# A change to a kernel

A Trainium2 kernel in raw Bass. Each change is traced through the code before it is run; then its result is given, and at the end why.

## The inputs

From the reference program:

~~~python
D_MODEL = 1024
BATCH = 1
SEQ = 1024
DEPTH = 2
DEC_BATCH = 8
DEC_SEQ = 4
PAST_LEN = 1024
PAGE_SIZE = 128
MIX_WIDTH = D_MODEL
M_HEADS = 4
M_DV = (MIX_WIDTH // 2) // M_HEADS
M_DK = M_DV // 2
M_WIDTH = M_HEADS * M_DV
M_CHUNK = 64
GATE_CAP = 15.0
A_HEADS = 4
A_NOPE = 128
A_ROPE = 64
A_DV = (MIX_WIDTH - M_WIDTH) // A_HEADS
A_WIDTH = A_HEADS * A_DV
Q_RANK = 384
KV_RANK = 256
LAT_DIM = KV_RANK + A_ROPE
ROPE_THETA = 10000.0
Q_BLOCK = 128
D_FF = 2816
CONV_W = 3
PLE_DIM = 256
EPS = 1e-6
IN_SIZES = (M_HEADS * M_DK, M_HEADS * M_DK, M_WIDTH, M_WIDTH, M_HEADS, M_HEADS, Q_RANK, KV_RANK, A_ROPE)
kernel_name = 'hymba_mlstm_mla_convffn_step'
~~~

The reference program's inputs, by name, type and shape:

~~~text
x_prompt: float32 [1, 1024, 1024]
x_sample: float32 [8, 4, 1024]
p_prompt: float32 [2, 1, 1024, 256]
p_sample: float32 [2, 8, 4, 256]
cache_mla: float32 [2, 80, 128, 320]
state_mlstm_C: float32 [2, 8, 4, 64, 128]
state_mlstm_n: float32 [2, 8, 4, 64]
state_mlstm_m: float32 [2, 8, 4]
state_ffn_conv: float32 [2, 8, 2, 5632]
page_table: int32 [8, 8]
norm_mix: float32 [2, 1024]
w_in: float32 [2, 1024, 2248]
m_gate_bias: float32 [2, 2, 4]
m_norm: float32 [2, 4, 128]
mla_q_norm: float32 [2, 384]
mla_w_uq: float32 [2, 384, 768]
mla_kv_norm: float32 [2, 256]
mla_w_uk: float32 [2, 256, 4, 128]
mla_w_uv: float32 [2, 256, 4, 128]
w_out: float32 [2, 1024, 1024]
norm_ffn: float32 [2, 1024]
ffn_w_up: float32 [2, 1024, 5632]
ffn_conv: float32 [2, 3, 5632]
ffn_conv_b: float32 [2, 5632]
ffn_w_down: float32 [2, 2816, 1024]
ple_norm: float32 [2, 1024]
ple_w_gate: float32 [2, 1024, 1024]
ple_w_proj: float32 [2, 256, 1024]
final_norm: float32 [1024]
~~~

## The kernel

This version passes the check below. Parts that the changes do not touch are left out, as marked.

~~~python
import contextlib
from contextlib import ExitStack
import numpy as np
import concourse.bass as bass
from concourse import mybir
F32 = mybir.dt.float32
F32R = mybir.dt.float32r
I32 = mybir.dt.int32
ALU = mybir.AluOpType
ACT = mybir.ActivationFunctionType
AXX = mybir.AxisListType.X
P = 128
D_MODEL, SEQ, DEPTH = 1024, 1024, 2
DEC_BATCH, DEC_SEQ, PAGE, N_PAGES = 8, 4, 128, 8
M_HEADS, M_DK, M_DV = 4, 64, 128
A_HEADS, A_NOPE, A_ROPE, A_DV = 4, 128, 64, 128
Q_RANK, KV_RANK = 384, 256
D_FF, CONV_W, PLE_DIM = 2816, 3, 256
EPS, GATE_CAP, ROPE_THETA = 1e-6, 15.0, 10000.0
KX = D_MODEL // P
NS = DEC_BATCH * DEC_SEQ
NT = SEQ + NS
NC = 3
CH = NT // NC
TT = SEQ // P + 1
NTP = TT * P
JW = 2048
FT = D_FF // P
# ... lines 29 to 40 left out
V_MIX, V_FFN, V_PLE, V_MN, V_QN, V_KVN, V_GB = 0, 8, 16, 24, 28, 31, 33
V_CW = 35
V_CB = V_CW + 2 * FT * CONV_W
V_N = V_CB + 2 * FT
class Phase:
    def __init__(self, nc, names):
        self.nc, self.stack = nc, ExitStack()
        self.by_name = {}
        for name, count in names.items():
            got = [self.stack.enter_context(nc.semaphore(f"{name}_{i}")) for i in range(count)]
            self.by_name[name] = got if count > 1 else got[0]
        self.all = [s for g in self.by_name.values() for s in (g if isinstance(g, list) else [g])]
# ... lines 53 to 60 left out
def phase(nc, **names):
    ph = Phase(nc, names)
    with nc.Block() as block:
        yield ph, block
    ph.close()
class Chain:
    def __init__(self, eng, sem, base=0):
        self.eng, self.sem, self.base, self.n = eng, sem, base, 0
# ... lines 69 to 72 left out
RING = dict(stage_loaded=2, hi_made=1, lo_made=1)
class WeightRing:
    def __init__(self, nc, st, ph, name, slots=2):
        self.ph = ph
        self.stage = st.enter_context(nc.sbuf_tensor(f"{name}_weight_stage", [P, slots, JW], F32))
        self.parts = st.enter_context(nc.sbuf_tensor(f"{name}_weight_parts", [P, slots, 2, JW], F32R))
    def load(self, sp, j, src, width, slot=None, half=None, free=None):
        slot = j % 2 if slot is None else slot
        if free is None:
            free = j >= 2
        if free:
            sp.wait_ge(self.ph["lo_made"], j - 1)
        sp.dma_start(self.stage[:, slot, 0:width], src).then_inc(self.ph["stage_loaded"][slot], 16)
    def hi(self, act, j, width, used=None, slot=None, half=None, dst=None):
        slot = j % 2 if slot is None else slot
        half = j // 2 if half is None else half
        act.wait_ge(self.ph["stage_loaded"][slot], (half + 1) * 16)
        if used is not None:
            act.wait_ge(*used)
        dst = self.parts[:, slot] if dst is None else dst
        act.activation(dst[:, 0, 0:width], self.stage[:, slot, 0:width], ACT.Copy).then_inc(self.ph["hi_made"], 1)
    def lo(self, dve, j, width, slot=None, dst=None):
        slot = j % 2 if slot is None else slot
        dve.wait_ge(self.ph["hi_made"], j + 1)
        dst = self.parts[:, slot] if dst is None else dst
        dve.tensor_tensor(dst[:, 1, 0:width], self.stage[:, slot, 0:width], dst[:, 0, 0:width].bitcast(F32),
                          ALU.subtract).then_inc(self.ph["lo_made"], 1)
# ... lines 100 to 103 left out
class Core:
    def __init__(self, op):
        self.const_in = op["const_in"]
        self.cos_sin = op["cos_sin"]
        self.reset_rows = op["reset_rows"]
        self.x_in = op["x_in"]
        self.p_in = op["p_in"]
        self.vec_in = op["vec_in"]
        self.final_in = op["final_in"]
        self.w_in = op["w_in"]
        self.w_uq = op["w_uq"]
        self.w_ukv = op["w_ukv"]
        self.w_ukT = op["w_ukT"]
        self.w_out = op["w_out"]
        self.w_up = op["w_up"]
        self.w_down = op["w_down"]
        self.w_gate = op["w_gate"]
        self.w_proj = op["w_proj"]
        self.cache = op["cache"]
        self.page_table = op["page_table"]
        self.state_in = op["state_in"]
        self.m_in = op["m_in"]
        self.conv_in = op["conv_in"]
        self.y_out = op["y_out"]
        self.lat_out = op["lat_out"]
        self.state_p_out = op["state_p_out"]
        self.state_s_out = op["state_s_out"]
        self.m_out = op["m_out"]
        self.conv_out = op["conv_out"]
def ds1(i):
# ... lines 134 to 167 stand in the diff
        self.ph, self.core = ph, core
        self.sq = st.enter_context(nc.sbuf_tensor(f"{name}_squares", [P, 2, CH], F32))
    def square(self, act, X, g):
# ... lines 171 to 173 left out
        dst = self.core.norm[:, chunk(c)] if t == 0 else self.sq[:, g % 2, :]
# ... lines 175 to 183 left out
def first_squares(nc, core):
    with ExitStack() as st:
        X = st.enter_context(nc.sbuf_tensor("x_first", [P, KX, NT], F32))
        ph, block = st.enter_context(phase(nc, **SQUARES, x_loaded=KX, x_stored=KX))
# ... lines 188 to 198 left out
        def _(act):
            for g in range(KX * NC):
                if g % NC == 0:
                    act.wait_ge(ph["x_loaded"][g // NC], 16)
                squares.square(act, X, g)
        @block.vector
        def _(dve):
            for g in range(KX * NC):
                squares.add(dve, g)
# ... lines 208 to 221 stand in the diff
        @block.tensor
        def _(pe):
            norm.sums(pe)
        @block.scalar
        def _(act):
            norm.root(act)
        @block.vector
        def _(dve):
# ... lines 230 to 256 stand in the diff
        @block.sync
        def _(sp):
            n_og = 0
# ... lines 260 to 272 left out
            for j in range(2, FMJ + TMJ):
                weights(j)
                if j - 2 < FMJ:
# ... lines 276 to 282 stand in the diff
            for i in range(2):
                sp.wait_ge(ph["og_stored"][i], 16 * 6)
        @block.gpsimd
        def _(pool):
            pool.memset(vTM[:, :, :, M_DV:M_DV + 1], 1.0).then_inc(ph["ones_made"], 1)
# ... lines 288 to 320 stand in the diff
                    act.wait_ge(ph["mm_done"], g + 1)
# ... lines 322 to 373 stand in the diff
                                x = [H[:, i, k, chunk(c)] for i in range(2)]
                                mm = product3(pe, ps[:, g % NB, 0:CH], w, x, k == 0, k == KX - 1)
                            else:
                                w = [W[:, i, k * 256:(k + 1) * 256] for i in range(2)]
                                at = t * P if t < TT - 1 else NT - P
# ... lines 379 to 387 left out
        ph, block = st.enter_context(phase(nc, loaded=1, act_done=1, dve_done=1, tr_done=1, zeroed=1,
                                           m_ready=1, m_stored=1))
        ps = core.psum
# ... lines 391 to 468 left out
        def sb(name, shape):
            return st.enter_context(nc.sbuf_tensor(name, shape, F32))
# ... lines 471 to 479 left out
        ph, block = st.enter_context(phase(
            nc, zeroed=1, bcast_done=1, kT_done=1, s_done=1, num_done=1, upd_done=1, kT_made=1,
            dm_made=1, decay_made=1, qa_made=1, sd_made=1, kw_made=1, den_step=1, h_made=1,
            state_made=1, sq_step=1, stored=1))
        ps = core.psum
# ... lines 485 to 623 left out
        def sb(name, shape):
            return st.enter_context(nc.sbuf_tensor(name, shape, F32))
# ... lines 626 to 637 left out
        ph, block = st.enter_context(phase(nc, loaded=1, bcast_done=1, kT_done=1, s_done=1, num_done=1,
                                           upd_done=1, kT_made=1, step=1, decay_made=1, kwb_made=1,
                                           state_made=1, sq_step=1, stored=1))
        ps = core.psum
# ... lines 642 to 749 left out
        og = st.enter_context(nc.sbuf_tensor("og_all", [P, 4, NT], F32))
        rt = st.enter_context(nc.sbuf_tensor("h_rms", [P, 2, 4 * TT], F32))
        ph, block = st.enter_context(phase(nc, loaded=1, rt_made=1, rs_step=1, hn_made=1, tr_done=1,
                                           cat_made=1))
        ps = core.psum
# ... lines 755 to 793 left out
def mla_queries(nc, core, cq, ckv, kr, cqp, latp, qn, qr):
    l = core.l
    with ExitStack() as st:
        sq = st.enter_context(nc.sbuf_tensor("mla_sq", [P, 2, NTP], F32))
# ... lines 798 to 800 left out
        ph, block = st.enter_context(phase(
            nc, **RING, pad=1, cs_loaded=1, sq_made=1, sq_used=1, rt_made=1, rs_made=1, rb_done=1,
            scaled=1, ahi_made=1, alo_made=1, mm_done=1, bank_free=1, rot_done=1, rope_step=1, ropec=1, roped=1,
            lat_stored=1))
        ring = WeightRing(nc, st, ph, "mla_queries")
        ps = core.psum
        W = 3 * 256
        NB = 3
# ... lines 809 to 898 left out
            def low(i):
                src, _, dst, k = tiles[i]
                dve.wait_ge(ph["ahi_made"], i + 1)
                dve.tensor_tensor(dst[:, 1, k, :], src, dst[:, 0, k, :].bitcast(F32), ALU.subtract)\
                   .then_inc(ph["alo_made"], 1)
# ... lines 904 to 936 left out
def load_pages(sp, core, b, dst, loaded, part=slice(0, PW)):
# ... lines 938 to 940 left out
        src = core.cache[ds1(core.l), ds1(page), :, part].rearrange("l g p n -> (l g p) n")
# ... lines 942 to 945 left out
        ph, block = st.enter_context(phase(nc, **RING, mm_done=1, kn_made=1, vt_made=1))
        ring = WeightRing(nc, st, ph, "mla_expand", slots=1)
        ps = core.psum
# ... lines 949 to 994 left out
        ph, block = st.enter_context(phase(
            nc, s_done=1, masked=1, max_step=1, neg_made=1,
            exp_done=1, rec_step=1, p_made=1, tr_done=1, pt_made=1, o_done=1, o_used=1, pages_loaded=1))
        ps = core.psum
        QT = SEQ // P
        blocks = [(h, i) for h in range(A_HEADS) for i in range(QT)]
        groups = [[(n, j0, min(j0 + 4, i + 1)) for j0 in range(0, i + 1, 4)] for n, (h, i) in enumerate(blocks)]
# ... lines 1002 to 1108 left out
        def sb(name, shape, dt=F32):
            return st.enter_context(nc.sbuf_tensor(name, shape, dt))
# ... lines 1111 to 1124 left out
        ph, block = st.enter_context(phase(
            nc, w_loaded=1, pages_loaded=5, latents_loaded=3, zeroed=1, ql_done=1, q_made=1,
            new_done=1, new_made=1, s_done=1, stepd=1, exp_done=1, tr_done=1, pt_made=1, o_done=1,
            o_made=1, oT_done=1, oT_made=1, ha_done=1, ha_made=1))
        ps = core.psum
# ... lines 1130 to 1271 left out
    NB = 8
    with ExitStack() as st:
        ph, block = st.enter_context(phase(nc, **RING, **SQUARES, x_loaded=1, chi_made=1, clo_made=1, mm_done=1,
                                           x_made=1))
        squares = Squares(nc, st, ph, core, "out_projection")
        ring = WeightRing(nc, st, ph, "out_projection")
        ps = core.psum
# ... lines 1279 to 1335 left out
US = 2 + SEQ
UW = US + DEC_BATCH * (CONV_W - 1 + DEC_SEQ)
def conv_ffn(nc, core, H, X):
# ... lines 1339 to 1341 left out
    UP_G, DOWN_G = 2 * NC, KX * NC
    STEP_G = 2 * UP_G + DOWN_G
    with ExitStack() as st:
        def sb(name, shape, dt=F32):
            return st.enter_context(nc.sbuf_tensor(name, shape, dt))
        gp = sb("g_parts", [P, 2, 2, NT], F32R)
        u = sb("u_padded", [P, 2, UW])
        t = sb("conv_sum", [P, 2, NT])
        hist = sb("conv_history", [P, 2 * FT, DEC_BATCH, CONV_W - 1])
# ... lines 1351 to 1361 stand in the diff
            return row[:, US:UW].rearrange("p (b n) -> p b n", b=DEC_BATCH)
        def tokens(row):
            return row[:, SEQ:NT].rearrange("p (b n) -> p b n", b=DEC_BATCH)
# ... lines 1365 to 1373 left out
        def _(sp):
            sp.dma_start(hist[:], core.conv_in[ds1(l)].rearrange("l p f b n -> (l p) f b n"))\
              .then_inc(ph["hist_loaded"], 16)
            def load(j, slot, kind, f, free):
                w = core.w_up if kind == "up" else core.w_down
                ring.load(sp, j, w[ds1(l), ds1(f)].rearrange("l f p n -> (l f p) n"), JW, slot=slot, free=free)
# ... lines 1380 to 1390 left out
        def _(pool):
            for q in range(2):
                pool.memset(u[:, q, 0:CONV_W - 1], 0.0).then_inc(ph["zeroed"], 1)
            def tails(f):
                pool.wait_ge(ph["u_free"], f * UP_G + UP_G)
                for q in range(2):
                    at = ds1(f + q * FT)
# ... lines 1398 to 1400 left out
                op.then_inc(ph["tail_made"], 1)
            tails(0)
            tails(1)
            with pool.Fori(0, BODIES) as m:
                for i in range(4):
                    tails(m * 4 + 2 + i)
# ... lines 1407 to 1472 stand in the diff
                            dve.wait_ge(ph["conv_step"], base + 2)
                        dve.scalar_tensor_tensor(t[:, q, 0:SEQ], row[:, tap:tap + SEQ], w, t[:, q, 0:SEQ],
                                                 ALU.mult, ALU.add).then_inc(ph["conv_step"], 1)
                        dve.scalar_tensor_tensor(tokens(t[:, q]), samples(row)[:, :, tap:tap + DEC_SEQ], w,
                                                 tokens(t[:, q]), ALU.mult, ALU.add)\
                           .then_inc(ph["conv_step"], 1)
                dve.wait_ge(ph["silu_made"], f + 1)
                dve.wait_ge(ph["conv_step"], f * 8 + 8)
                dve.tensor_tensor(t[:, 1, :], t[:, 0, :], t[:, 1, :], ALU.mult).then_inc(ph["g_made"], 1)
# ... lines 1482 to 1485 left out
            def add_down(g, last=False):
                for k in range(KX):
                    for c in range(NC):
                        n = k * NC + c
                        dve.wait_ge(ph["mm_done"], g + n + 1)
                        dve.tensor_tensor(X[:, k, chunk(c)], X[:, k, chunk(c)], ps[:, (6 + n) % 8, 0:CH],
                                          ALU.add).then_inc(ph["x_made"], 1)
                        if last and n >= 2:
                            squares.add(dve, n - 2)
                if last:
# ... lines 1496 to 1529 stand in the diff
        def _(pe):
            def up(j, slot, f, down=None):
                pe.wait_ge(ph["lo_made"], j + 1)
                for q in range(2):
                    for c in range(NC):
                        pe.wait_ge(ph["u_free"], f * UP_G + (NC * q + c + 1 - UP_G))
# ... lines 1536 to 1543 left out
            def down(j, slot, i, before):
                pe.wait_ge(ph["lo_made"], j + 1)
                pe.wait_ge(ph["glo_made"], i * 2 + 2)
                for t_ in range(KX):
                    for c in range(NC):
# ... lines 1549 to 1553 left out
                        for k in range(2):
                            o = k * D_MODEL + t_ * P
                            w = [ring.parts[:, slot, i_, o:o + P] for i_ in range(2)]
                            mm = product3(pe, ps[:, (6 + n) % 8, 0:CH], w,
                                          [gp[:, i_, k, chunk(c)] for i_ in range(2)], k == 0, k == 1)
# ... lines 1559 to 1565 stand in the diff
                    (ja, _, fa, _), (jb, _, i, _), (jc, _, fc, _) = body(m)[s:s + 3]
                    up(ja, s % 2, fa)
                    down(jb, (s + 1) % 2, i, fa)
                    up(jc, s % 2, fc, down=i)
            down(3 * STEPS - 1, 0, STEPS - 1, FT - 1)
def layer_embedding(nc, core, H, X):
    l = core.l
    with ExitStack() as st:
        def sb(name, shape, dt=F32):
# ... lines 1575 to 1593 stand in the diff
                sp.dma_start(core.x_dram[:, k, :], X[:, k, :]).then_inc(ph["x_stored"], 16)
            sp.wait_ge(ph["x_stored"], 16 * KX)
# ... lines 1596 to 1617 stand in the diff
            act.wait_ge(ph["x_made"], KX * NC)
# ... lines 1619 to 1646 stand in the diff
                    dve.tensor_tensor(X[:, k, chunk(c)], X[:, k, chunk(c)], sg[:, g % 2, :], ALU.add)\
                       .then_inc(ph["x_made"], 1)
                    if g >= 2:
# ... lines 1650 to 1653 left out
        def _(pe):
            norm.sums(pe)
            def projection(g):
                t, c = g // NC, g % NC
                for k in range(2):
                    o = k * D_MODEL + t * P
                    w = [wp[:, q, o:o + P] for q in range(2)]
# ... lines 1661 to 1676 stand in the diff
                    w = [ring.parts[:, j % 2, q, o:o + P] for q in range(2)]
                    mm = product3(pe, ps[:, g % 4, 0:CH], w, [H[:, q, k, chunk(c)] for q in range(2)],
                                  k == 0, k == KX - 1)
                mm.then_inc(ph["mm_done"], 1)
                projection(g)
def load_phase(nc, pairs):
    with phase(nc, copied=1) as (ph, block):
# ... lines 1684 to 1688 left out
def build_program(nc, operands, n_pool):
    core = Core(operands)
    core.n_pool = n_pool
    core.x_dram = nc.dram_tensor("x_residual", (P, KX, NT), F32).ap()
    core.og_dram = nc.dram_tensor("out_gate", (P, 4, NT), F32).ap()
    with ExitStack() as whole:
        def keep(stack, name, shape, dt=F32, side=None):
            return stack.enter_context(nc.sbuf_tensor(name, shape, dt, side=side))
        core.psum = whole.enter_context(nc.psum_tensor("psum", [P, 8, 512], F32))
        core.const = keep(whole, "constants", [P, C_N])
        core.vec = keep(whole, "vectors", [P, V_N])
        core.norm = keep(whole, "norm", [P, NT])
        final = keep(whole, "final_gain", [P, KX])
        core.page_ids = keep(whole, "page_ids", [1, DEC_BATCH * N_PAGES], I32)
        core.ident = core.const[:, C_ID:C_ID + P]
        core.ones = core.const[:, C_ONE:C_ONE + P]
        core.one_col = core.const[:, C_ONE:C_ONE + 1]
        core.eps = core.const[:, C_EPS:C_EPS + 1]
# ... lines 1707 to 1709 left out
        with nc.Fori(0, DEPTH) as l:
# ... lines 1711 to 1713 left out
            with ExitStack() as mix:
                ckv = keep(mix, "ckv", [P, 2, NT])
                kr = keep(mix, "k_rope", [P, NT])
                latent = ExitStack()
                cq = keep(latent, "cq", [P, 3, NT])
                with ExitStack() as st:
                    H = keep(st, "h_parts", [P, 2, KX, NT], F32R, side="right")
# ... lines 1721 to 1799 left out
def tiles(w, width):
    L, K, N = w.shape
# ... lines 1802 to 1808 left out
def kernel(**inputs):
# ... lines 1810 to 1812 left out
    L = DEPTH
# ... lines 1814 to 1834 left out
    vec = np.zeros((L, P, V_N), np.float32)
    for at, name in ((V_MIX, "norm_mix"), (V_FFN, "norm_ffn"), (V_PLE, "ple_norm"), (V_QN, "mla_q_norm"),
                     (V_KVN, "mla_kv_norm")):
# ... lines 1838 to 1855 left out
    conv = w["state_ffn_conv"].reshape(L, DEC_BATCH, CONV_W - 1, 2 * FT, P).transpose(0, 4, 3, 1, 2)
# ... lines 1857 to 1864 left out
        "w_gate": tiles(w["ple_w_gate"], 256), "w_proj": tiles(w["ple_w_proj"], D_MODEL)[:, 0],
# ... lines 1866 to 1905 left out
~~~

## The check

Each version is built for the chip and then run in the instruction-level simulator with its race detector on. The run must end, and the outputs must be finite and agree with the reference within bounds. A version can fail by a data race, a semaphore race, a deadlock, NaN or inf, wrong values, a read of memory that it has not written, or a refusal by the build. The simulator fills memory that was never written with NaN and refuses most reads of bytes that still belong to an earlier tile.

## Change 1, to the kernel above

~~~diff
--- before.py
+++ after.py
@@ -134,34 +134,37 @@
     return bass.ds(i, 1)
 def chunk(c):
     return slice(c * CH, (c + 1) * CH)
-NORM = dict(sum_made=1, rt_made=1, rb_made=1, hf_made=1, nhi_made=1, nlo_made=1)
+NORM = dict(sum_made=1, rt_made=1, rb_made=1, nhi_made=1, nlo_made=1)
 class Norm:
-    def __init__(self, ph, core, source, scaled_to, gain, out=None):
-        self.ph, self.core, self.source, self.scaled_to = ph, core, source, scaled_to
-        self.gain, self.out = gain, out
+    ORDER = (2, 0, 1)
+    def __init__(self, ph, core, source, gain, out=None, banks=(6, 7, 5), rs=None):
+        self.ph, self.core, self.source = ph, core, source
+        self.rs = core.norm if rs is None else rs
+        self.gain, self.out, self.banks = gain, out, banks
     def sums(self, pe):
-        for c in range(NC):
-            mm = pe.matmul(self.core.psum[:, c, 0:CH], self.core.ones, self.core.norm[:, chunk(c)],
-                           start=True, stop=True)
-        mm.then_inc(self.ph["sum_made"], 1)
+        for c in self.ORDER:
+            pe.matmul(self.core.psum[:, self.banks[c], 0:CH], self.core.ones, self.core.norm[:, chunk(c)],
+                      start=True, stop=True).then_inc(self.ph["sum_made"], 1)
     def root(self, act):
-        act.wait_ge(self.ph["sum_made"], 1)
-        act.activation(self.core.norm[:].rearrange("p (c n) -> p c n", c=NC), self.core.psum[:, 0:NC, 0:CH],
-                       ACT.Sqrt, bias=self.core.eps, scale=1.0 / D_MODEL).then_inc(self.ph["rt_made"], 1)
+        for n, c in enumerate(self.ORDER):
+            act.wait_ge(self.ph["sum_made"], n + 1)
+            act.activation(self.rs[:, chunk(c)], self.core.psum[:, self.banks[c], 0:CH],
+                           ACT.Sqrt, bias=self.core.eps, scale=1.0 / D_MODEL).then_inc(self.ph["rt_made"], 1)
     def inverse(self, dve):
-        dve.wait_ge(self.ph["rt_made"], 1)
-        dve.reciprocal(self.core.norm[:], self.core.norm[:]).then_inc(self.ph["rb_made"], 1)
+        dve.wait_ge(self.ph["rt_made"], NC)
+        dve.reciprocal(self.rs[:], self.rs[:]).then_inc(self.ph["rb_made"], 1)
         dve.wait_ge(self.ph["rb_made"], 1)
-    def scale(self, dve, k):
-        dve.scalar_tensor_tensor(self.scaled_to(k), self.source(k), self.gain[:, k:k + 1], self.core.norm[:],
-                                 ALU.mult, ALU.mult).then_inc(self.ph["hf_made"], 1)
+    def scale(self, dve, k, done):
+        dve.scalar_tensor_tensor(self.source(k), self.source(k), self.gain[:, k:k + 1], self.core.norm[:],
+                                 ALU.mult, ALU.mult).then_inc(done, 1)
     def high(self, act, k):
-        act.wait_ge(self.ph["hf_made"], k + 1)
-        act.activation(self.out[:, 0, k, :], self.scaled_to(k), ACT.Copy).then_inc(self.ph["nhi_made"], 1)
+        act.activation(self.out[:, 0, k, :], self.source(k), ACT.Copy, scale=self.gain[:, k:k + 1])\
+           .then_inc(self.ph["nhi_made"], 1)
     def low(self, dve, k):
         dve.wait_ge(self.ph["nhi_made"], k + 1)
-        dve.tensor_tensor(self.out[:, 1, k, :], self.scaled_to(k), self.out[:, 0, k, :].bitcast(F32),
-                          ALU.subtract).then_inc(self.ph["nlo_made"], 1)
+        dve.scalar_tensor_tensor(self.out[:, 1, k, :], self.source(k), self.gain[:, k:k + 1],
+                                 self.out[:, 0, k, :].bitcast(F32), ALU.mult, ALU.subtract)\
+           .then_inc(self.ph["nlo_made"], 1)
 SQUARES = dict(sq_made=1, sq_used=1)
 class Squares:
     def __init__(self, nc, st, ph, core, name):
@@ -208,14 +211,14 @@
 def final_norm(nc, core, gain):
     with ExitStack() as st:
         X = st.enter_context(nc.sbuf_tensor("x_last", [P, KX, NT], F32))
-        ph, block = st.enter_context(phase(nc, **NORM, x_loaded=KX, y_stored=KX))
-        norm = Norm(ph, core, lambda k: X[:, k, :], lambda k: X[:, k, :], gain)
+        ph, block = st.enter_context(phase(nc, **NORM, x_loaded=KX, y_made=1, y_stored=KX))
+        norm = Norm(ph, core, lambda k: X[:, k, :], gain)
         @block.sync
         def _(sp):
             for k in range(KX):
                 sp.dma_start(X[:, k, :], core.x_dram[:, k, :]).then_inc(ph["x_loaded"][k], 16)
             for k in range(KX):
-                sp.wait_ge(ph["hf_made"], k + 1)
+                sp.wait_ge(ph["y_made"], k + 1)
                 sp.dma_start(core.y_out[:, k, :], X[:, k, :]).then_inc(ph["y_stored"][k], 16)
             for k in range(KX):
                 sp.wait_ge(ph["y_stored"][k], 16)
@@ -230,27 +233,30 @@
             norm.inverse(dve)
             for k in range(KX):
                 dve.wait_ge(ph["x_loaded"][k], 16)
-                norm.scale(dve, k)
-def first_job(pe, ph, ps, W, H, split, groups=2 * NC):
+                norm.scale(dve, k, ph["y_made"])
+def first_job(pe, ph, ps, W, H, split, groups=2 * NC, rooted=None):
     for k in range(KX):
         pe.wait_ge(split, k + 1)
         for g in range(groups):
+            if rooted is not None and k == 0 and g == 2 * NC - 1:
+                pe.wait_ge(rooted, 1)
             o = k * 256 + g // NC * P
             mm = product3(pe, ps[:, g, 0:CH], [W[:, i, o:o + P] for i in range(2)],
                           [H[:, i, k, chunk(g % NC)] for i in range(2)], k == 0, k == KX - 1)
             if k == KX - 1:
                 mm.then_inc(ph["mm_done"], 1)
 def in_projection(nc, core, l, H, qT, kTM, vTM, gates, cq, ckv, kr):
-    NB = 8
+    NB = 7
     FMJ, TMJ = 6, 3
     XS = 3
     with ExitStack() as st:
         xs = st.enter_context(nc.sbuf_tensor("x_tiles", [P, XS, NT], F32))
         og = xs[:, 0:2, 0:CH]
-        ph, block = st.enter_context(phase(nc, **RING, **NORM, mm_done=1, bank_free=1,
+        columns_ = st.enter_context(nc.sbuf_tensor("norm_columns", [P, 2, TT], F32))
+        ph, block = st.enter_context(phase(nc, **RING, **NORM, mm_done=1, scaled=1, bank_free=1, gated=1,
+                                           columns_done=1, columns_made=1,
                                            og_stored=2, ones_made=1, x_loaded=XS))
-        norm = Norm(ph, core, lambda k: xs[:, k % XS, :], lambda k: xs[:, k % XS, :],
-                    core.vec[:, V_MIX:V_MIX + KX], H)
+        norm = Norm(ph, core, lambda k: xs[:, k % XS, :], core.vec[:, V_MIX:V_MIX + KX], H)
         ring = WeightRing(nc, st, ph, "in_projection")
         ps = core.psum
         OM = range(2, 6)
@@ -276,7 +282,7 @@
                     for t in (2 * (j - 2), 2 * (j - 2) + 1):
                         if t in OM:
                             for c in range(NC):
-                                sp.wait_ge(ph["bank_free"], 3 * t + c + 1)
+                                sp.wait_ge(ph["gated"], n_og + 1)
                                 sp.dma_start(core.og_dram[:, t - 2, chunk(c)], og[:, n_og % 2, :])\
                                   .then_inc(ph["og_stored"][n_og % 2], 16)
                                 n_og += 1
@@ -288,33 +294,19 @@
             pool.wait_ge(ph["ones_made"], 1)
         @block.scalar
         def _(act):
-            n_og = 0
-            def evacuate(j):
-                nonlocal n_og
-                for t in (2 * j, 2 * j + 1):
-                    for c in range(NC):
-                        g = 3 * t + c
-                        act.wait_ge(ph["mm_done"], g + 1)
-                        src = ps[:, g % NB, 0:CH]
-                        if t in OM:
-                            if n_og >= 2:
-                                act.wait_ge(ph["og_stored"][n_og % 2], 16 * (n_og // 2))
-                            act.activation(og[:, n_og % 2, :], src, ACT.Sigmoid).then_inc(ph["bank_free"], 1)
-                            n_og += 1
-                            continue
-                        if t < 2:
-                            dst = qT[:, t, chunk(c)]
-                        elif t < 9:
-                            dst = cq[:, t - 6, chunk(c)]
-                        elif t < 11:
-                            dst = ckv[:, t - 9, chunk(c)]
-                        else:
-                            act.activation(gates[0:4, 0, chunk(c)], src[64:68], ACT.Copy)
-                            act.activation(gates[0:4, 1, chunk(c)], src[96:100], ACT.Copy)
-                            act.activation(kr[64:128, chunk(c)], src[0:64], ACT.Copy)
-                            act.activation(kr[0:64, chunk(c)], src[0:64], ACT.Copy).then_inc(ph["bank_free"], 1)
-                            continue
-                        act.activation(dst, src, ACT.Copy).then_inc(ph["bank_free"], 1)
+            def gate(t):
+                for c in range(NC):
+                    n = NC * (t - OM[0]) + c
+                    act.wait_ge(ph["scaled"], NC * t + c + 1)
+                    act.activation(og[:, n % 2, :], og[:, n % 2, :], ACT.Sigmoid).then_inc(ph["gated"], 1)
+            def rows_out():
+                for c in range(NC):
+                    act.wait_ge(ph["scaled"], NC * 11 + c + 1)
+                    src = og[:, c % 2, :]
+                    act.activation(gates[0:4, 0, chunk(c)], src[64:68], ACT.Copy)
+                    act.activation(gates[0:4, 1, chunk(c)], src[96:100], ACT.Copy)
+                    act.activation(kr[64:128, chunk(c)], src[0:64], ACT.Copy)
+                    act.activation(kr[0:64, chunk(c)], src[0:64], ACT.Copy).then_inc(ph["gated"], 1)
             def evacuate_tm(j):
                 for c in range(TT):
                     g = 36 + TT * j + c
@@ -322,52 +314,96 @@
                     to, fro = (slice(0, P), slice(0, P)) if c < TT - 1 else (slice(0, NS), slice(P - NS, P))
                     src = ps[fro, g % NB, 0:256]
                     if j == 0:
-                        act.activation(kTM[to, c, :], src, ACT.Copy, scale=M_DK ** -0.5)\
+                        act.activation(kTM[to, c, :], src, ACT.Copy, scale=columns_[fro, 1, c:c + 1])\
                            .then_inc(ph["bank_free"], 1)
                     else:
                         act.activation(vTM[to, c, 2 * j - 2:2 * j, 0:M_DV],
-                                       src.rearrange("p (h n) -> p h n", h=2), ACT.Copy)\
+                                       src.rearrange("p (h n) -> p h n", h=2), ACT.Copy,
+                                       scale=columns_[fro, 0, c:c + 1])\
                            .then_inc(ph["bank_free"], 1)
             norm.root(act)
-            ring.hi(act, 0, JW)
             for k in range(KX):
+                act.wait_ge(ph["x_loaded"][k % XS], 16 * (k // XS + 1))
                 norm.high(act, k)
-                if k == 2:
+                if k == 0:
+                    ring.hi(act, 0, JW)
+                if k == 3:
                     ring.hi(act, 1, JW)
             for j in range(FMJ + TMJ):
                 if 1 <= j < FMJ + TMJ - 1:
                     done = 6 * min(j, FMJ) + TT * max(j - FMJ, 0)
                     ring.hi(act, j + 1, JW, (ph["mm_done"], done))
-                if j < FMJ:
-                    evacuate(j)
-                else:
+                if j == 1:
+                    act.wait_ge(ph["columns_done"], 1)
+                    act.activation(columns_[:, 0, :], ps[:, 7, 0:TT], ACT.Copy)
+                    act.activation(columns_[:, 1, :], ps[:, 7, 0:TT], ACT.Copy, scale=M_DK ** -0.5)\
+                       .then_inc(ph["columns_made"], 1)
+                if j in (1, 2):
+                    gate(2 * j)
+                    gate(2 * j + 1)
+                elif j == FMJ - 1:
+                    rows_out()
+                elif j >= FMJ:
+                    if j == FMJ:
+                        act.wait_ge(ph["columns_made"], 1)
                     evacuate_tm(j - FMJ)
         @block.vector
         def _(dve):
-            norm.inverse(dve)
+            def scaled(t):
+                for c in range(NC):
+                    g = NC * t + c
+                    dve.wait_ge(ph["mm_done"], g + 1)
+                    if t < 2:
+                        dst = qT[:, t, chunk(c)]
+                    elif t < 6:
+                        n = NC * (t - OM[0]) + c
+                        if n >= 2:
+                            dve.wait_ge(ph["og_stored"][n % 2], 16 * (n // 2))
+                        dst = og[:, n % 2, :]
+                    elif t < 9:
+                        dst = cq[:, t - 6, chunk(c)]
+                    elif t < 11:
+                        dst = ckv[:, t - 9, chunk(c)]
+                    else:
+                        dve.wait_ge(*((ph["gated"], 12 + c - 1) if c >= 2 else (ph["og_stored"][c % 2], 16 * 6)))
+                        dst = og[:, c % 2, :]
+                    dve.tensor_tensor(dst, ps[:, g % NB, 0:CH], core.norm[:, chunk(c)], ALU.mult)\
+                       .then_inc(ph["scaled"], 1)
             for k in range(KX):
-                dve.wait_ge(ph["x_loaded"][k % XS], 16 * (k // XS + 1))
-                norm.scale(dve, k)
                 if k == 0:
+                    norm.low(dve, 0)
                     ring.lo(dve, 0, JW)
                 else:
-                    norm.low(dve, k - 1)
-            norm.low(dve, KX - 1)
-            for j in range(1, FMJ + TMJ):
+                    norm.low(dve, k)
+                if k == 4:
+                    norm.inverse(dve)
+            for j in range(FMJ):
+                ring.lo(dve, j + 1, JW)
+                scaled(2 * j)
+                scaled(2 * j + 1)
+            for j in range(FMJ + 1, FMJ + TMJ):
                 ring.lo(dve, j, JW)
         @block.tensor
         def _(pe):
             norm.sums(pe)
             pe.wait_ge(ph["lo_made"], 1)
-            first_job(pe, ph, ps, ring.parts[:, 0], H, ph["nlo_made"])
+            first_job(pe, ph, ps, ring.parts[:, 0], H, ph["nlo_made"], rooted=ph["rt_made"])
+            pe.wait_ge(ph["rb_made"], 1)
+            for c in range(TT):
+                at = c * P if c < TT - 1 else NT - P
+                mm = pe.matmul(ps[:, 7, c:c + 1], core.norm[0:1, at:at + P], core.ones[0:1, 0:1],
+                               start=True, stop=True)
+            mm.then_inc(ph["columns_done"], 1)
             g = 2 * NC
             for j in range(1, FMJ + TMJ):
                 pe.wait_ge(ph["lo_made"], j + 1)
                 W = ring.parts[:, j % 2]
                 for t in range(2 if j < FMJ else TT):
                     for c in range(NC if j < FMJ else 1):
-                        if g >= NB:
-                            pe.wait_ge(ph["bank_free"], g - NB + 1)
+                        if NB <= g < NB + 36:
+                            pe.wait_ge(ph["scaled"], g - NB + 1)
+                        elif g >= NB + 36:
+                            pe.wait_ge(ph["bank_free"], g - NB - 36 + 1)
                         for k in range(KX):
                             if j < FMJ:
                                 w = [W[:, i, k * 256 + t * P:k * 256 + (t + 1) * P] for i in range(2)]
@@ -1351,11 +1387,12 @@
         tail = sb("conv_tail", [P, 2 * FT, DEC_BATCH + 1, CONV_W - 1])
         token = sb("start_token", [P, 1])
         ph, block = st.enter_context(phase(
-            nc, **RING, **NORM, **SQUARES, hist_loaded=1, zeroed=1, mm_done=1, u_free=1, x_made=1, conv_step=1,
+            nc, **RING, **NORM, **SQUARES, hist_loaded=1, hist_set=1, zeroed=1, mm_done=1, u_free=1, x_made=1,
+            conv_set=1, conv_step=1,
             tail_made=1, silu_made=1, g_made=1, ghi_made=1, glo_made=1, tail_stored=1))
         ring = WeightRing(nc, st, ph, "conv_ffn")
         squares = Squares(nc, st, ph, core, "conv_ffn")
-        norm = Norm(ph, core, lambda k: X[:, k, :], lambda k: t[:, k % 2, :], core.vec[:, V_FFN:V_FFN + KX], H)
+        norm = Norm(ph, core, lambda k: X[:, k, :], core.vec[:, V_FFN:V_FFN + KX], H)
         ps = core.psum
         vec = core.vec
         def samples(row):
@@ -1407,66 +1444,87 @@
         @block.scalar
         def _(act):
             act.wait_ge(ph["hist_loaded"], 16)
-            def evacuate(f, g, first=False):
+            def history(f, first=False):
                 if not first:
                     act.wait_ge(ph["tail_made"], f)
+                    act.wait_ge(ph["conv_step"], f * 8)
+                for q in range(2):
+                    act.activation(samples(u[:, q])[:, :, 0:CONV_W - 1],
+                                   hist[:, ds1(f + q * FT)].rearrange("p f b n -> p (f b) n"),
+                                   ACT.Copy).then_inc(ph["hist_set"], 1)
+            def last_tap(f, first=False):
+                if not first:
                     act.wait_ge(ph["glo_made"], f)
                 for q in range(2):
                     tile = f + q * FT
-                    act.activation(samples(u[:, q])[:, :, 0:CONV_W - 1],
-                                   hist[:, ds1(tile)].rearrange("p f b n -> p (f b) n"), ACT.Copy)
+                    act.wait_ge(ph["u_free"], f * UP_G + NC * (q + 1))
                     w2 = vec[:, ds1(tile * CONV_W + V_CW + CONV_W - 1)]
                     bias = vec[:, ds1(tile + V_CB)]
-                    for c in range(NC):
-                        act.wait_ge(ph["mm_done"], g + NC * q + c + 1)
-                        src = ps[:, NC * q + c, 0:CH]
-                        n = CH if c < NC - 1 else SEQ - 2 * CH
-                        act.activation(u[:, q, 2 + c * CH:2 + c * CH + n], src[:, 0:n], ACT.Copy)
-                        if c == NC - 1:
-                            act.activation(samples(u[:, q])[:, :, CONV_W - 1:],
-                                           src[:, n:CH].rearrange("p (b n) -> p b n", b=DEC_BATCH), ACT.Copy)
-                        op = act.activation(t[:, q, chunk(c)], src, ACT.Identity, bias=bias, scale=w2)
-                        op.then_inc(ph["u_free"], 1)
-                act.wait_ge(ph["conv_step"], f * 8 + 4)
-                act.activation(t[:, 0, :], t[:, 0, :], ACT.Silu).then_inc(ph["silu_made"], 1)
+                    act.activation(t[:, q, 0:SEQ], u[:, q, 2:US], ACT.Identity, bias=bias, scale=w2)
+                    act.activation(tokens(t[:, q]), samples(u[:, q])[:, :, CONV_W - 1:], ACT.Identity, bias=bias,
+                                   scale=w2).then_inc(ph["conv_set"], 1)
+                    if q == 0:
+                        act.wait_ge(ph["conv_step"], f * 8 + 4)
+                        act.activation(t[:, 0, :], t[:, 0, :], ACT.Silu).then_inc(ph["silu_made"], 1)
             def g_hi(f, slot, down_done=None):
                 act.wait_ge(ph["g_made"], f + 1)
                 if down_done is not None:
                     act.wait_ge(ph["mm_done"], down_done)
                 act.activation(gp[:, 0, slot, :], t[:, 1, :], ACT.Copy).then_inc(ph["ghi_made"], 1)
             norm.root(act)
-            ring.hi(act, 0, JW)
             for k in range(KX):
                 norm.high(act, k)
-                if k == 2:
+                if k == 0:
+                    ring.hi(act, 0, JW)
+                if k == 3:
                     ring.hi(act, 1, JW)
-            evacuate(0, 0, first=True)
+            history(0, first=True)
+            last_tap(0, first=True)
             g_hi(0, 0)
             ring.hi(act, 2, JW, (ph["mm_done"], UP_G))
-            evacuate(1, UP_G)
+            history(1)
+            last_tap(1)
             g_hi(1, 1)
             with act.Fori(0, BODIES) as m:
                 jobs = body(m)
                 for s in (0, 3):
                     (ja, _, fa, ga), (jb, _, _, gb), (jc, _, fc, gc) = jobs[s:s + 3]
                     ring.hi(act, jb, JW, (ph["mm_done"], ga), slot=(s + 1) % 2, half=m * 3 + 1 + (s + 1) // 2)
-                    evacuate(fa, ga)
+                    history(fa)
+                    last_tap(fa)
                     ring.hi(act, jc, JW, (ph["mm_done"], gb), slot=s % 2, half=m * 3 + 1 + (s + 2) // 2)
                     g_hi(fa, 0, gc)
                     ring.hi(act, jc + 1, JW, (ph["mm_done"], gc), slot=(s + 1) % 2,
                             half=m * 3 + 1 + (s + 3) // 2)
-                    evacuate(fc, gc)
+                    history(fc)
+                    last_tap(fc)
                     g_hi(fc, 1)
             for n in range(KX * NC):
                 act.wait_ge(ph["x_made"], (STEPS - 1) * DOWN_G + 1 + n + 1)
                 squares.square(act, X, n)
         @block.vector
         def _(dve):
-            def conv(f):
+            def rows_in(g, q):
+                for c in range(NC):
+                    dve.wait_ge(ph["mm_done"], g + NC * q + c + 1)
+                    src, rs = ps[:, NC * q + c, 0:CH], core.norm[:, chunk(c)]
+                    n = CH if c < NC - 1 else SEQ - 2 * CH
+                    op = dve.tensor_tensor(u[:, q, 2 + c * CH:2 + c * CH + n], src[:, 0:n], rs[:, 0:n], ALU.mult)
+                    if c == NC - 1:
+                        op = dve.tensor_tensor(samples(u[:, q])[:, :, CONV_W - 1:],
+                                               src[:, n:CH].rearrange("p (b n) -> p b n", b=DEC_BATCH),
+                                               rs[:, n:CH].rearrange("p (b n) -> p b n", b=DEC_BATCH), ALU.mult)
+                    op.then_inc(ph["u_free"], 1)
+            def conv(f, g, first=False):
+                if not first:
+                    dve.wait_ge(ph["tail_made"], f)
                 for q in range(2):
+                    rows_in(g, q)
                     tile = f + q * FT
                     row, base = u[:, q], f * 8 + 4 * q
+                    dve.wait_ge(ph["hist_set"], f * 2 + q + 1)
                     dve.wait_ge(ph["u_free"], f * UP_G + NC * (q + 1))
+                    dve.wait_ge(ph["conv_set"], f * 2 + q + 1)
                     for i, tap in enumerate((1, 0)):
                         w = vec[:, ds1(tile * CONV_W + V_CW + tap)]
                         if i:
@@ -1496,34 +1554,30 @@
                     squares.add(dve, KX * NC - 2)
                     squares.add(dve, KX * NC - 1)
             dve.memset(token[:], 0.0).then_inc(ph["x_made"], 1)
-            norm.inverse(dve)
             for k in range(KX):
-                if k >= 2:
-                    dve.wait_ge(ph["nlo_made"], k - 1)
-                norm.scale(dve, k)
+                norm.low(dve, k)
                 if k == 0:
                     ring.lo(dve, 0, JW)
-                else:
-                    norm.low(dve, k - 1)
-            norm.low(dve, KX - 1)
+                if k == 4:
+                    norm.inverse(dve)
             ring.lo(dve, 1, JW)
             dve.wait_ge(ph["zeroed"], 2)
-            conv(0)
+            conv(0, 0, first=True)
             g_lo(0, 0)
             ring.lo(dve, 2, JW)
-            conv(1)
+            conv(1, UP_G)
             g_lo(1, 1)
             with dve.Fori(0, BODIES) as m:
                 jobs = body(m)
                 for s in (0, 3):
                     (ja, _, fa, ga), (jb, _, _, gb), (jc, _, fc, gc) = jobs[s:s + 3]
                     ring.lo(dve, jb, JW, slot=(s + 1) % 2)
-                    conv(fa)
+                    conv(fa, ga)
                     ring.lo(dve, jc, JW, slot=s % 2)
                     add_down(gb)
                     g_lo(fa, 0)
                     ring.lo(dve, jc + 1, JW, slot=(s + 1) % 2)
-                    conv(fc)
+                    conv(fc, gc)
                     g_lo(fc, 1)
             add_down(LAST_G, last=True)
         @block.tensor
@@ -1559,7 +1613,7 @@
                         mm.then_inc(ph["mm_done"], 1)
             norm.sums(pe)
             pe.wait_ge(ph["lo_made"], 1)
-            first_job(pe, ph, ps, ring.parts[:, 0], H, ph["nlo_made"])
+            first_job(pe, ph, ps, ring.parts[:, 0], H, ph["nlo_made"], rooted=ph["rt_made"])
             up(1, 1, 1)
             with pe.Fori(0, BODIES) as m:
                 for s in (0, 3):
@@ -1575,19 +1629,25 @@
             return st.enter_context(nc.sbuf_tensor(name, shape, dt))
         wp = sb("proj_parts", [P, 2, JW], F32R)
         pp = sb("p_parts", [P, 2, 2, NT], F32R)
-        pf = sb("p_in", [P, 2, NT])
+        pf = sb("p_in", [P, NT])
+        rs = sb("norm_scale", [P, NT])
         sg = sb("gate_sigmoid", [P, 2, CH])
         ph, block = st.enter_context(phase(nc, **RING, **NORM, **SQUARES, p_loaded=1, phi_made=1, plo_made=1,
-                                           mm_done=1, sg_made=1, prod_made=1, x_made=1, x_stored=1))
+                                           mm_done=1, scaled=1, sg_made=1, prod_made=1, x_made=1, x_stored=1))
         ring = WeightRing(nc, st, ph, "layer_embedding")
         squares = Squares(nc, st, ph, core, "layer_embedding")
-        norm = Norm(ph, core, lambda k: X[:, k, :], lambda k: pf[:, k % 2, :], core.vec[:, V_PLE:V_PLE + KX], H)
+        norm = Norm(ph, core, lambda k: X[:, k, :], core.vec[:, V_PLE:V_PLE + KX], H, banks=(4, 5, 6), rs=rs)
         ps = core.psum
         @block.sync
         def _(sp):
-            sp.dma_start(pf[:], core.p_in[ds1(l)].rearrange("l p k n -> (l p) k n")).then_inc(ph["p_loaded"], 16)
-            ring.load(sp, 0, core.w_proj[ds1(l)].rearrange("l p n -> (l p) n"), JW)
-            for j in range(1, 5):
+            ring.load(sp, 0, core.w_gate[ds1(l), 0].rearrange("l p n -> (l p) n"), JW)
+            ring.load(sp, 1, core.w_proj[ds1(l)].rearrange("l p n -> (l p) n"), JW)
+            for k in range(2):
+                if k:
+                    sp.wait_ge(ph["plo_made"], k)
+                sp.dma_start(pf[:], core.p_in[ds1(l), :, k, :].rearrange("l p n -> (l p) n"))\
+                  .then_inc(ph["p_loaded"], 16)
+            for j in range(2, 5):
                 ring.load(sp, j, core.w_gate[ds1(l), j - 1].rearrange("l p n -> (l p) n"), JW)
             for k in range(KX):
                 sp.wait_ge(ph["x_made"], (k + 1) * NC)
@@ -1596,22 +1656,24 @@
         @block.scalar
         def _(act):
             norm.root(act)
-            act.wait_ge(ph["p_loaded"], 16)
-            act.activation(pp[:, 0], pf[:], ACT.Copy).then_inc(ph["phi_made"], 1)
-            ring.hi(act, 0, JW, dst=wp)
-            ring.hi(act, 1, JW)
             for k in range(KX):
                 norm.high(act, k)
-            ring.hi(act, 2, JW)
+                if k == 0:
+                    ring.hi(act, 0, JW)
+                if k == 3:
+                    ring.hi(act, 1, JW, dst=wp)
+                if k in (4, 7):
+                    i = k // 7
+                    act.wait_ge(ph["p_loaded"], 16 * (i + 1))
+                    act.activation(pp[:, 0, i, :], pf[:], ACT.Copy).then_inc(ph["phi_made"], 1)
+            ring.hi(act, 2, JW, dst=ring.parts[:, 1])
             for j in range(4):
                 if j and j + 2 < 5:
-                    ring.hi(act, j + 2, JW, (ph["mm_done"], 12 * j))
+                    ring.hi(act, j + 2, JW, (ph["mm_done"], 12 * j), dst=ring.parts[:, (j + 1) % 2])
                 for i in range(6):
                     g = 6 * j + i
-                    act.wait_ge(ph["mm_done"], 2 * g + 2 if g >= 4 else 4 + g + 1)
-                    if g >= 2:
-                        act.wait_ge(ph["x_made"], g - 1)
-                    act.activation(sg[:, g % 2, :], ps[:, g % 4, 0:CH], ACT.Sigmoid).then_inc(ph["sg_made"], 1)
+                    act.wait_ge(ph["scaled"], g + 1)
+                    act.activation(sg[:, g % 2, :], sg[:, g % 2, :], ACT.Sigmoid).then_inc(ph["sg_made"], 1)
                     if g:
                         act.wait_ge(ph["x_made"], g)
                         squares.square(act, X, g - 1)
@@ -1619,28 +1681,36 @@
             squares.square(act, X, KX * NC - 1)
         @block.vector
         def _(dve):
-            norm.inverse(dve)
-            dve.wait_ge(ph["phi_made"], 1)
-            dve.tensor_tensor(pp[:, 1], pf[:], pp[:, 0].bitcast(F32), ALU.subtract).then_inc(ph["plo_made"], 1)
-            ring.lo(dve, 0, JW, dst=wp)
-            dve.wait_ge(ph["plo_made"], 1)
+            def scaled(g):
+                if g >= 2:
+                    dve.wait_ge(ph["x_made"], g - 1)
+                dve.wait_ge(ph["mm_done"], g + 1 if g < 4 else 2 * g + 1)
+                dve.tensor_tensor(sg[:, g % 2, :], ps[:, g % 4, 0:CH], rs[:, chunk(g % NC)], ALU.mult)\
+                   .then_inc(ph["scaled"], 1)
             for k in range(KX):
-                if k >= 2:
-                    dve.wait_ge(ph["nlo_made"], k - 1)
-                norm.scale(dve, k)
+                norm.low(dve, k)
                 if k == 0:
-                    ring.lo(dve, 1, JW)
-                else:
-                    norm.low(dve, k - 1)
-            norm.low(dve, KX - 1)
-            ring.lo(dve, 2, JW)
+                    ring.lo(dve, 0, JW)
+                if k == 3:
+                    norm.inverse(dve)
+                if k in (4, 7):
+                    i = k // 7
+                    dve.wait_ge(ph["phi_made"], i + 1)
+                    dve.tensor_tensor(pp[:, 1, i, :], pf[:], pp[:, 0, i, :].bitcast(F32), ALU.subtract)\
+                       .then_inc(ph["plo_made"], 1)
+            ring.lo(dve, 1, JW, dst=wp)
+            ring.lo(dve, 2, JW, dst=ring.parts[:, 1])
+            scaled(0)
             for j in range(4):
                 if j and j + 2 < 5:
-                    ring.lo(dve, j + 2, JW)
+                    ring.lo(dve, j + 2, JW, dst=ring.parts[:, (j + 1) % 2])
                 for i in range(6):
                     g = 6 * j + i
                     k, c = g // NC, g % NC
+                    if g + 1 < KX * NC:
+                        scaled(g + 1)
                     dve.wait_ge(ph["sg_made"], g + 1)
+                    dve.wait_ge(ph["mm_done"], 4 + g + 1 if g < 4 else 2 * g + 2)
                     dve.tensor_tensor(sg[:, g % 2, :], sg[:, g % 2, :], ps[:, 4 + g % 4, 0:CH], ALU.mult)\
                        .then_inc(ph["prod_made"], 1)
                     dve.wait_ge(ph["prod_made"], g + 1)
@@ -1661,16 +1731,17 @@
                     mm = product3(pe, ps[:, 4 + g % 4, 0:CH], w, [pp[:, q, k, chunk(c)] for q in range(2)],
                                   k == 0, k == 1)
                 mm.then_inc(ph["mm_done"], 1)
-            pe.wait_ge(ph["plo_made"], 1)
             pe.wait_ge(ph["lo_made"], 1)
+            first_job(pe, ph, ps, ring.parts[:, 0], H, ph["nlo_made"], groups=4)
+            pe.wait_ge(ph["rt_made"], NC)
+            pe.wait_ge(ph["plo_made"], 2)
+            pe.wait_ge(ph["lo_made"], 2)
             for g in range(4):
                 projection(g)
-            pe.wait_ge(ph["lo_made"], 2)
-            first_job(pe, ph, ps, ring.parts[:, 1], H, ph["nlo_made"], groups=4)
             for g in range(4, KX * NC):
-                j, t, c = g // 6 + 1, g // NC, g % NC
+                j, t, c = g // 6, g // NC, g % NC
                 if g % 6 == 0:
-                    pe.wait_ge(ph["lo_made"], j + 1)
+                    pe.wait_ge(ph["lo_made"], j + 2)
                 pe.wait_ge(ph["x_made"], g - 3)
                 for k in range(KX):
                     o = k * 256 + (t % 2) * P
~~~

### Trace

1. Hunks in order.
 - `Norm`: `hf_made` is dropped, `sums` and `root` go chunk by chunk (order 2, 0, 1) through `banks`, `rs` may be a buffer of its own, and `high`/`low` apply the gain.
 - `final_norm`: `y_made` replaces `hf_made`.
 - `first_job` gains `rooted`. `in_projection` has `NB = 7`, `columns_`, `scaled`, `gated`, `columns_done`, `columns_made`.
 - SP waits on `gated`; ACT and DVE share the evacuation; PE writes bank 7 columns.
 - `conv_ffn`: `hist_set`, `conv_set`; DVE evacuates `u`, ACT makes the last tap.
 - `layer_embedding`: job order swapped, `pf` halved, `rs` added, `sg` filled by DVE.

2. Norm in place. `pe.matmul(psum[:, self.banks[c]...], ones, norm[:, chunk(c)])` increments per chunk, and `root` waits `sum_made >= n + 1` before writing the same chunk of `rs`. Could ACT overwrite `core.norm` while PE reads it? Chunk 2 is overwritten only after its own sum is complete; later sums read chunks 0 and 1. `inverse` waits `rt_made >= 3`. Closed.

3. Banks of the sums, default (6, 7, 5): chunk 2 in bank 5, chunk 0 in 6, chunk 1 in 7. `first_job` uses banks 0 to 5; at k=0, g=5 it waits `rooted >= 1`, which is the first root, chunk 2, bank 5. That is the bank needed. In `in_projection`, group 6 (bank 6) has no `scaled` wait, but PE has passed `rb_made >= 1`, which follows all three roots. The same wait covers bank 7.

4. Columns. K=1, stationary `core.norm[0:1, at:at+P]`, moving 1x1 one, output one column; nine columns, each with start. The Trainium skill's PSUM page says `first_mm` clears bits, not data, so earlier columns keep their values. Last column: at = 928, so rows 96 to 127 are tokens 1024 to 1055, which matches `fro`. ACT reads bank 7 after `columns_done`; groups mod 7 never return there. `kTM` gets rs times M_DK^-0.5, `vTM` gets rs. ACT waits `columns_made` before use. The scale starts on the partition of the input.

5. PE bank waits in `in_projection`. g=7 waits `scaled` 1 (group 0, bank 0); g=42 waits 36 (group 35, bank 0); g=43 waits `bank_free` 1 (group 36, bank 1). `scaled` totals 36 and `bank_free` now counts only the token-major groups. Agreed.

6. `og` slots. They alias `xs`. Is `xs` still read? The first `og` write follows `mm_done >= 7`, after all eight `nlo_made`; both readers of `xs` are done. n=2 waits `og_stored[0] >= 16`, n=11 waits `og_stored[1] >= 80`. Row 11: c=0 and c=1 wait 96, the six stores of each slot; c=2 waits `gated >= 13`, the first increment of `rows_out` after twelve gates. SP waits 1 to 12. Correct.

7. Deadlock in `in_projection`. DVE j=0: `lo(1)`, needing `hi(1)`, issued at k=3. ACT j=1: `hi(2)` waits `mm_done` 6; then the columns, needing `rb_made`, given by DVE at k=4; then gates 2 and 3 wait up to `scaled` 12. DVE j=1: `lo(2)` then scaled(2). SP reaches the first stores after `weights(3)`; the printed ring wait asks `lo_made >= 2`, already given. ACT j=5 does `hi(6)` before `rows_out`, and DVE does `lo(6)` before scaled(11). No cycle. The refill of `xs` is in left-out lines; `high` and `low` are its only readers, in the same order as before.

8. `conv_ffn` writes of `u`. `rows_in` writes columns 2+c*352, last length 320, ending at 1026 = US, and 32 sample tokens. Prior readers: Pool (`tail_made >= f`), ACT's `last_tap(f-1)` (both `conv_set` waits of conv(f-1)), DVE's own taps (before `g_made`, which waits `conv_step`). History: ACT waits `tail_made >= f` and `conv_step >= 8f`, so the last taps have read it. `hist_set` reaches 2f+2, with DVE waiting 2f+q+1. Pool's tail read is partly left out; it waits all six `u_free`, and history changes for f+1 only after its increment. The history of this same f was once ordered by ACT before `u_free`; the two newest inputs of a sample lie among four new tokens, so the tail needs none of it.

9. `conv_ffn` writes of `t`. `last_tap(f)` waits `glo_made >= f`; this follows the product of t[0] and t[1] and the last read of t[1]. DVE taps wait `conv_set` 2f+q+1. Silu waits 8f+4, the four taps of q=0. Could ACT and DVE stall each other? ACT q=0 needs three `u_free`; DVE needs `conv_set`; ACT silu needs the taps; DVE moves to the q=1 rows without silu; ACT q=1 then needs six. For fc, DVE runs `g_lo(fa)` first. Linear.

10. `u_free` still counts six per f and now marks the only PSUM reads of the up groups, by DVE; up(1) waits 3q+c+1. Down groups enter banks 6 and 7 after `glo_made`, behind `inverse`. DVE reads `core.norm` as rs to the last tile; `Squares` rewrites it only after `x_made` of the last `add_down`, later in DVE's FIFO. Closed by that count.

11. `layer_embedding`. Here squares rewrite `core.norm` during the loop, yet rs is `norm_scale`, so nothing is clobbered. Sums use banks 4 to 6; first_job uses 0 to 3; projections wait `rt_made >= 3`. `mm_done`: 1-4 main, 5-8 projection, then 2g+1 and 2g+2; DVE's waits agree. Weights: parts 0 for g 0-5, parts 1 for 6-11 (`lo_made` 3), parts 0 rewritten after `mm_done` 12, parts 1 after 24.

12. `pf` reuse: SP waits `plo_made >= 1`, which follows `phi_made` 1, so both readers are done. ACT k=7 waits 32; DVE gives `plo_made` at k=4. No cycle. `sg`: scaled(g+1) waits `x_made >= g`, so group g-1 is finished with that slot. PE g+1 waits `x_made >= g-2`, already reached; at g=11, scaled(12) needs `lo_made` 4, given before g=6. Space is neutral: NT removed, NT added; `columns_` is 72 bytes.

13. Operands: `scalar_tensor_tensor` with one [P,1] scalar, at most one PSUM input per DVE op, and 4-byte types are all within the skill's rules; ACT scale as a per-partition operand is allowed. The final norm waits `y_made` k+1, incremented by `scale`.

14. Forecast: every suspicion closed. The riskiest new access is `rows_in` over a `u` shared by ACT, DVE and Pool, closed by `tail_made` and the two `conv_set` waits. Residual doubt lies in left-out lines. A pass is expected.

Verdict before the run: it passes the check (chance of passing: 82 in 100).

### Result

The version passed the check.

## Why change 1 passed

A near version failed with a data race:

~~~text
RaceCondition: Single-core race (core 0)
READ(norm) without proper synchronization with prior op WRITE(norm) which is Activation instruction #628, but this READ is only synchronized with Activation instructions through #627.
Prior Instruction I-11487 : ACT Activation wait:S[x_made_0]>=1 out=[dt.float32@norm_set:[[1056, 128], [1, 352]]] in=[dt.float32@x_set:[[8448, 128], [1, 352]], 0, 1, 0] func=ActivationFunctionType.Square  update:S[sq_made_0]++1
[cut]
~~~

From that version to this one (the hunks that bear on the fault; 4 others are left out):

~~~diff
--- before.py
+++ after.py
@@ -138,6 +138,7 @@
 class Norm:
     ORDER = (2, 0, 1)
-    def __init__(self, ph, core, source, gain, out=None, banks=(6, 7, 5)):
+    def __init__(self, ph, core, source, gain, out=None, banks=(6, 7, 5), rs=None):
         self.ph, self.core, self.source = ph, core, source
+        self.rs = core.norm if rs is None else rs
         self.gain, self.out, self.banks = gain, out, banks
     def sums(self, pe):
@@ -148,9 +149,9 @@
         for n, c in enumerate(self.ORDER):
             act.wait_ge(self.ph["sum_made"], n + 1)
-            act.activation(self.core.norm[:, chunk(c)], self.core.psum[:, self.banks[c], 0:CH],
+            act.activation(self.rs[:, chunk(c)], self.core.psum[:, self.banks[c], 0:CH],
                            ACT.Sqrt, bias=self.core.eps, scale=1.0 / D_MODEL).then_inc(self.ph["rt_made"], 1)
     def inverse(self, dve):
         dve.wait_ge(self.ph["rt_made"], NC)
-        dve.reciprocal(self.core.norm[:], self.core.norm[:]).then_inc(self.ph["rb_made"], 1)
+        dve.reciprocal(self.rs[:], self.rs[:]).then_inc(self.ph["rb_made"], 1)
         dve.wait_ge(self.ph["rb_made"], 1)
     def scale(self, dve, k, done):
@@ -1629,5 +1630,6 @@
         wp = sb("proj_parts", [P, 2, JW], F32R)
         pp = sb("p_parts", [P, 2, 2, NT], F32R)
-        pf = sb("p_in", [P, 2, NT])
+        pf = sb("p_in", [P, NT])
+        rs = sb("norm_scale", [P, NT])
         sg = sb("gate_sigmoid", [P, 2, CH])
         ph, block = st.enter_context(phase(nc, **RING, **NORM, **SQUARES, p_loaded=1, phi_made=1, plo_made=1,
@@ -1635,5 +1637,5 @@
         ring = WeightRing(nc, st, ph, "layer_embedding")
         squares = Squares(nc, st, ph, core, "layer_embedding")
-        norm = Norm(ph, core, lambda k: X[:, k, :], core.vec[:, V_PLE:V_PLE + KX], H, banks=(4, 5, 6))
+        norm = Norm(ph, core, lambda k: X[:, k, :], core.vec[:, V_PLE:V_PLE + KX], H, banks=(4, 5, 6), rs=rs)
         ps = core.psum
         @block.sync
@@ -1679,5 +1686,5 @@
                     dve.wait_ge(ph["x_made"], g - 1)
                 dve.wait_ge(ph["mm_done"], g + 1 if g < 4 else 2 * g + 1)
-                dve.tensor_tensor(sg[:, g % 2, :], ps[:, g % 4, 0:CH], core.norm[:, chunk(g % NC)], ALU.mult)\
+                dve.tensor_tensor(sg[:, g % 2, :], ps[:, g % 4, 0:CH], rs[:, chunk(g % NC)], ALU.mult)\
                    .then_inc(ph["scaled"], 1)
             for k in range(KX):
~~~

The riskiest place is `layer_embedding`, where the next norm's squares start inside the loop that still needs the current scale. `Squares.square` takes `dst = self.core.norm[:, chunk(c)] if t == 0`, so squares of groups 0 to 2 overwrite `core.norm` while groups up to 23 still need a scale. The version keeps the reciprocal root elsewhere: `rs = sb("norm_scale", [P, NT])`, passed as `rs=rs`; `root` and `inverse` write `self.rs`, and `scaled` multiplies by `rs[:, chunk(g % NC)]`.

The near version read `core.norm[:, chunk(g % NC)]` there. Its message names a Square writing `norm`, first 352 columns, after `x_made` 1: group 0's square. The unsynchronised read is likely `scaled(3)`, the next use of chunk 0. Before it DVE has waited `sg_made` for 2, which ACT raises just before that square; this fits "through #627" against #628. The rule, from the message, is that a read needs synchronization, here a wait, covering the prior write. A late read would also take squares for scales; that value was not run.

The halved `pf` offsets the new buffer's size. `conv_ffn` may keep `core.norm`, because its squares wait for `x_made` of the last `add_down`, behind every `rows_in` on DVE.

On a chip. No chip run of this version is shown, and a pass in the simulator leaves that open.

The trace in hindsight. The forecast was right. Step 11 decided it: squares rewrite `core.norm` during the loop, "yet rs is `norm_scale`, so nothing is clobbered". Step 10 gives the matching reason for `conv_ffn`. Steps 7 and 8 rested partly on left-out lines, the refill of `xs` and Pool's tail read; the passing run settles both for the simulator. Step 14 named `rows_in` as the riskiest access, while the near version broke at the one closed in step 11.

To carry over. When a scale is moved from before a matmul to its evacuation, its buffer must live until the last group: check whether the same loop already writes the next norm's squares into that buffer.
